# A change to a kernel

A Trainium2 kernel in Tile. Each change is traced through the code before it is run; then its result is given, and at the end why.

## The inputs

From the reference program:

~~~python
D_MODEL = 1024
BATCH = 1
SEQ = 512
DEPTH = 2
GRID_W = 64
CTX_LEN = 256
HEAD_DIM = 64
NA_HEADS = 6
NA_WIN_R = 8
NA_WIN_C = 16
SG_GROUPS = 4
SG_CHUNK = 128
GQA_Q_HEADS = 6
GQA_KV_HEADS = 2
Q_BLOCK = 128
ROPE_THETA = 10000.0
D_A = NA_HEADS * HEAD_DIM
D_B = SG_GROUPS * HEAD_DIM
D_C = GQA_Q_HEADS * HEAD_DIM
D_MIX = D_A + D_B + D_C
D_KV_C = GQA_KV_HEADS * HEAD_DIM
IN_SIZES = (D_A, D_A, D_A, 2 * D_B, D_C, D_KV_C, D_KV_C)
D_IN = 3 * D_A + 2 * D_B + D_C + 2 * D_KV_C
D_FF = int(math.ceil(8 * D_MODEL / 3 / 256)) * 256
N_MOD = 6
ALPHA = (2 * DEPTH) ** 0.25
BETA = (8 * DEPTH) ** -0.25
LN_EPS = 1e-6
kernel_name = "hybrid_na_sgmlp_gqa_deepnorm_prefix"
_drawn_inputs = setup_inputs
def setup_inputs(seed: int = 0) -> dict:
    key = jax.random.key(seed)
    ks = jax.random.split(key, 24)
    n = jax.random.normal
    f = jnp.float32
    return {
        "x": n(ks[0], (BATCH, SEQ, D_MODEL), f),
        "c": n(ks[1], (BATCH, D_MODEL), f),
        "ctx": n(ks[2], (BATCH, CTX_LEN, D_MODEL), f),
        "c_ctx": n(ks[3], (D_MODEL,), f),
        "w_mod": n(ks[4], (DEPTH, D_MODEL, N_MOD * D_MODEL), f) * (0.5 * D_MODEL ** -0.5),
        "b_mod": n(ks[5], (DEPTH, N_MOD * D_MODEL), f) * 0.02,
        "w_in": n(ks[6], (DEPTH, D_MODEL, D_IN), f) * D_MODEL ** -0.5,
        "rpb": n(ks[7], (DEPTH, NA_HEADS, 2 * NA_WIN_R - 1, 2 * NA_WIN_C - 1), f) * 0.02,
        "w_s": n(ks[8], (DEPTH, SG_GROUPS, SG_CHUNK, SG_CHUNK), f) * SG_CHUNK ** -0.5,
        "b_s": n(ks[9], (DEPTH, SG_GROUPS, SG_CHUNK), f) * 0.02,
        "g_sgu": 1.0 + 0.02 * n(ks[10], (DEPTH, D_B), f),
        "g_q": 1.0 + 0.02 * n(ks[11], (DEPTH, HEAD_DIM), f),
        "g_k": 1.0 + 0.02 * n(ks[12], (DEPTH, HEAD_DIM), f),
        "g_out": 1.0 + 0.02 * n(ks[13], (DEPTH, D_MIX), f),
        "w_o": n(ks[14], (DEPTH, D_MIX, D_MODEL), f) * (D_MIX ** -0.5 * BETA),
        "ln1_g": 1.0 + 0.02 * n(ks[15], (DEPTH, D_MODEL), f),
        "ln1_b": 0.02 * n(ks[16], (DEPTH, D_MODEL), f),
        "w_ffn_in": n(ks[17], (DEPTH, D_MODEL, 2 * D_FF), f) * D_MODEL ** -0.5,
        "w_ffn_out": n(ks[18], (DEPTH, D_FF, D_MODEL), f) * (D_FF ** -0.5 * BETA),
        "ln2_g": 1.0 + 0.02 * n(ks[19], (DEPTH, D_MODEL), f),
        "ln2_b": 0.02 * n(ks[20], (DEPTH, D_MODEL), f),
    }
def setup_inputs(seed=0):
    import zlib
    import numpy as np
    out = dict(_drawn_inputs(seed))
    spreads = {}
    factors = {'b_mod': 3.26, 'rpb': 8.0, 'b_s': 8.0, 'g_sgu': 8.0, 'g_q': 8.0, 'g_k': 8.0, 'g_out': 8.0}
    for name, (base, spread) in spreads.items():
        noise = np.random.default_rng([zlib.crc32(name.encode()), seed]).standard_normal(out[name].shape)
        drawn = base * np.exp(spread * noise) if base else spread * noise
        out[name] = jnp.asarray(drawn.astype(out[name].dtype))
    for name, factor in factors.items():
        out[name] = (out[name] * factor).astype(out[name].dtype)
    return out
~~~

## The kernel

This version passes the check below. Parts that the changes do not touch are left out, as marked.

~~~python
import heapq
from contextlib import ExitStack
import numpy as np
import concourse.bass as bass
import concourse.tile as tile
from concourse import mybir
from concourse._compat import with_exitstack
from concourse.masks import make_identity
F32 = mybir.dt.float32
F32R = mybir.dt.float32r
AF = mybir.ActivationFunctionType
ALU = mybir.AluOpType
AX = mybir.AxisListType
PSUM = bass.MemoryType.PSUM
DRAM = bass.MemoryType.DRAM
P = 128
D = 1024
KC = D // P
SEQ = 512
CTX = 256
TOK = SEQ + CTX
NT = TOK // P
NL = SEQ // P
ROWS = 8
COLS = 64
HD = 64
NH = 6
DFF = 2816
NFF = DFF // P
DEPTH = 2
ALPHA = (2 * DEPTH) ** 0.25
EPS = 1e-6
BIG = 1e30
WIN = 256
SPAN = 48 * ROWS
DCP = 63
QA, KA, VA, ZU, ZV, QC, KCOL, VC = 0, 384, 768, 1152, 1408, 1664, 2048, 2176
def head_perm():
    d = np.arange(HD).reshape(2, 2, 16)
    return d.transpose(1, 0, 2).reshape(-1)
# ... lines 41 to 57 left out
N_IN_PIECES = 9
def rope_tables():
    t = np.arange(SEQ)
    f = np.float32
    inv = (1.0 / (f(10000.0) ** (np.arange(16, dtype=f) / f(16)))).astype(f)
    row = (t // COLS).astype(f)
    col = (t % COLS).astype(f)
    ang = np.stack([row[:, None] * inv, col[:, None] * inv], axis=1).astype(f)
    cos = np.cos(ang.astype(np.float64)).astype(f).reshape(SEQ, 32)
    sin = np.sin(ang.astype(np.float64)).astype(f).reshape(SEQ, 32)
    c2 = np.concatenate([cos, cos], axis=1).reshape(NL, P, HD).transpose(1, 0, 2)
    s2 = np.concatenate([sin, -sin], axis=1).reshape(NL, P, HD).transpose(1, 0, 2)
    return np.ascontiguousarray(c2), np.ascontiguousarray(s2)
def window_masks():
    m = np.zeros((3, P, WIN), np.float32)
    for v, (cq0, ck0) in enumerate(((0, 0), (16, 8), (48, 32))):
        cq = cq0 + np.arange(P) // ROWS
        ck = ck0 + np.arange(WIN) // ROWS
        cs = np.clip(cq - 8, 0, COLS - 16)
        ok = (ck[None, :] >= cs[:, None]) & (ck[None, :] < cs[:, None] + 16)
        m[v] = np.where(ok, 0.0, BIG)
    return np.ascontiguousarray(m.transpose(1, 0, 2))
def lay_out(i):
    a = {k: np.asarray(v) for k, v in i.items()}
    L = DEPTH
# ... lines 83 to 113 left out
def bcast_rows(ap, n):
    return bass.AP(tensor=ap.tensor, offset=ap.offset, ap=[[0, P], [1, n]])
class Sched:
    def __init__(self):
        self.t, self.heap, self.n, self.inside, self.polls = 0.0, [], 0, False, []
    def at(self, when, fn):
        heapq.heappush(self.heap, (when, self.n, fn))
        self.n += 1
    def spawn(self, gen, delay=0.0):
        def step():
            d = next(gen, None)
            if d is not None:
                self.at(self.t + d, step)
        self.at(self.t + delay, step)
    def flush(self):
        if self.inside:
            return
        self.inside = True
        for p in self.polls:
            p()
        while self.heap and self.heap[0][0] <= self.t:
            heapq.heappop(self.heap)[2]()
        self.inside = False
    def tick(self, d):
        self.t += d
        self.flush()
    def wait(self, ready):
        while not ready():
            assert self.heap
            self.t = max(self.t, self.heap[0][0])
            self.flush()
    def drain(self):
        self.wait(lambda: not self.heap)
@with_exitstack
def tile_backbone(ctx: ExitStack, tc: tile.TileContext, io, out):
# ... lines 149 to 151 left out
    def pool(es, name, bufs=1, side=None, space=None):
        kw = dict(name=name, bufs=bufs)
        if side:
            kw["side"] = side
        if space is not None:
            kw["space"] = space
        if space != DRAM:
            kw["reuse_waits"] = "tile"
        return es.enter_context(tc.tile_pool(**kw))
# ... lines 161 to 163 left out
    rawp = pool(ctx, "rawp", 2)
    wap = pool(ctx, "wap", 1)
    ident = base.tile([P, P], F32, name="ident")
    make_identity(nc, ident)
    identr = base.tile([P, P], F32R, name="identr")
    nc.vector.tensor_copy(out=identr, in_=ident)
    mhalf = base.tile([P, 8], F32, name="mhalf")
    nc.gpsimd.memset(mhalf, -0.5)
    modT = [base.tile([P, 2, 4, KC], F32, name=f"modT{l}") for l in range(DEPTH)]
    gout = base.tile([P, DEPTH, KC], F32, name="gout")
    bs = base.tile([P, DEPTH, 4], F32, name="bs")
    cc = base.tile([P, 2, KC], F32, name="cc")
    cs = base.tile([P, KC, 32], F32, name="cs")
    wsT = base.tile([P, 4, P], F32, name="wsT")
    gsg = base.tile([P, 256], F32, name="gsg")
    SH1, SC1, SH2, SC2 = range(4)
    g_dram = dram.tile([DEPTH, 2, 2, D], F32, name="g_dram")
    e_dram = dram.tile([ROWS, DEPTH * NH, DCP, ROWS], F32, name="e_dram")
    t_dram = dram.tile([P, DEPTH * NH, SPAN], F32, name="t_dram")
    x_dram = dram.tile([SEQ, D], F32, name="x_dram")
    hp = pool(ctx, "hT")
    xh = hp.tile([P, KC, SEQ], F32R, name="xh")
    xl = hp.tile([P, KC, SEQ], F32R, name="xl")
    ch = hp.tile([P, KC, CTX], F32R, name="ch")
    cl_ = hp.tile([P, KC, CTX], F32R, name="cl")
    ps = {}
    def open_ps():
        ps["es"] = ExitStack()
        ps["acc"] = pool(ps["es"], "acc", 4, space=PSUM)
        ps["big"] = pool(ps["es"], "big", 2, space=PSUM)
    def acc(name, dt=F32):
        return ps["acc"].tile([P, 512], dt, tag="acc", name=name)
    def big(name, dt=F32):
        return ps["big"].tile([P, 1024], dt, tag="big", name=name)
    def copy_act(o, i, scale=1.0):
        nc.scalar.activation(out=o, in_=i, func=AF.Copy, scale=scale)
    def sub(e, o, a, b):
        e.tensor_tensor(out=o, in0=a, in1=b, op=ALU.subtract)
    class Stream:
        def __init__(self):
            self.items, self.raws, self.done, self.live = [], {}, {}, {}
            self.lp = self.cp = 0
            self.dma_t = 0.0
            self.wb = None
            self.free = {"a": 1, "b": 0}
            self.fast = False
            self.next_t = 0.0
            self.in_phase = True
            self.mods = {}
            self.gate = {}
        def open_b(self):
            self.es = ExitStack()
            self.wb = pool(self.es, "wbp", 2)
            self.free["b"] = 2
        def close_b(self):
            assert "b" not in self.live.values()
            self.es.close()
            self.free["b"] = 0
        def load(self):
            while self.lp < len(self.items) and self.lp < self.cp + 2:
                key, src = self.items[self.lp]
                raw = rawp.tile([P, 2048], F32, tag="raw", name="raw")
                dst = raw
                if key[0] == "out":
                    dst = raw.rearrange("p (i n) -> p i n", i=2)
                nc.sync.dma_start(out=dst, in_=src)
                self.dma_t = max(self.dma_t, sd.t + 2.0) + 2.8
                self.raws[key] = (raw, self.dma_t)
                self.lp += 1
        def poll(self, force=False):
            while self.cp < len(self.items):
                key, _ = self.items[self.cp]
                if key not in self.raws:
                    self.load()
                raw, ready = self.raws[key]
                if not force and (ready > sd.t or self.next_t > sd.t):
                    return
                if key[0] == "mod":
# ... lines 242 to 247 left out
                else:
                    b_ok = self.free["b"] and not (key[0] == "o" and self.in_phase)
                    slot = "a" if self.free["a"] else ("b" if b_ok else None)
                    if slot is None:
# ... lines 252 to 259 left out
        def split(self, key, raw, slot):
            self.free[slot] -= 1
            w = (wap if slot == "a" else self.wb).tile([P, 2, 2048], F32R, tag="w", name="w")
            for i in range(2):
                s = slice(1024 * i, 1024 * (i + 1))
                copy_act(w[:, 0, s], raw[:, s])
                e = nc.vector if self.fast else nc.gpsimd
                sub(e, w[:, 1, s], raw[:, s], w[:, 0, s].bitcast(F32))
            self.next_t = sd.t + 2.5
            self.done[key] = w
            self.live[key] = slot
        def get(self, *key):
            while key not in self.done:
                self.poll(force=True)
            w = self.done[key]
            return w[:, 0, :], w[:, 1, :]
        def release(self, *key):
            self.free[self.live.pop(key)] += 1
            del self.done[key]
        def finish_mods(self):
            while self.cp < len(self.items) and self.items[self.cp][0][0] == "mod":
                self.poll(force=True)
    st = Stream()
    IN_ORDER = (2, 3, 1, 0, 6, 7, 8, 5, 4)
    def mod_items(l, grp):
        return [(("mod", l, grp, k), io["w_mod"][l, k * P:(k + 1) * P, grp * 2048:(grp + 1) * 2048]) for k in range(KC)]
    for l in range(DEPTH):
# ... lines 287 to 298 left out
        for g in range(NFF // 2):
            for i in range(2):
                seq.append((("fin", l, 2 * g + i), io["w_ffn_in"][l, 2 * g + i].rearrange("p k a n -> p (k a n)")))
            if g:
                seq.append((("out", l, g - 1), io["w_ffn_out"][l, 2 * (g - 1) * P:2 * g * P, :].rearrange("(i p) n -> p i n", p=P)))
        g = NFF // 2 - 1
        seq.append((("out", l, g), io["w_ffn_out"][l, 2 * g * P:(2 * g + 2) * P, :].rearrange("(i p) n -> p i n", p=P)))
        if l + 1 < DEPTH:
            mods = [m for grp in range(3) for m in mod_items(l + 1, grp)]
# ... lines 308 to 313 left out
        st.items += seq
    sd.polls.append(st.poll)
    def rstd_of(var, n, scale=1.0):
        y = small.tile([P, 4, 8], F32, tag="nw", name="nw")
# ... lines 318 to 332 left out
    def rstd_pool(var, n, scale=1.0):
        y = small.tile([P, 2, 8], F32, tag="pw", name="pw")
        v, r = y[:, 0, 0:n], y[:, 1, 0:n]
        nc.gpsimd.tensor_scalar(out=v, in0=var, scalar1=scale, scalar2=EPS, op0=ALU.mult, op1=ALU.add)
        nc.gpsimd.tensor_tensor(out=r, in0=v, in1=mhalf[:, 0:n], op=ALU.pow)
        return r
    def stats(src, mv, width=D):
        n = max(1, width // 512)
        w = width // n
        s6 = small.tile([P, 2, 6], F32, tag="st", name="st")
        for i in range(n):
            nc.vector.bn_stats(out=s6[:, i, :], in_=src[:, i * w:(i + 1) * w])
        nc.vector.bn_aggr(out=mv, in_=s6[:, 0:n, :].rearrange("p a b -> p (a b)"))
    def make_mod(l, grp, pl, finish):
        state = {"k": 0}
        def step(raw):
            k = state["k"]
            if k == 0:
                state["ps"] = acc("mod_ps")
                state["bm"] = pl.tile([P, 512], F32, tag="bm", name="bm")
# ... lines 353 to 361 left out
            if k == KC - 1:
                rows = pl.tile([P, 512], F32, tag="rows", name="rows")
                nc.vector.tensor_tensor(out=rows, in0=mp, in1=state["bm"], op=ALU.add)
                sd.spawn(tail(rows), 0.8)
        def tail(rows):
# ... lines 367 to 371 left out
            tv = tp.rearrange("p (i j q) -> p j i q", i=4, j=4)
            for half, kd in enumerate(kinds):
                for s in range(2):
                    if isinstance(kd, tuple):
                        nc.vector.tensor_scalar(
                            out=modT[l][:, s, kd[0], :].rearrange("p (j i) -> p j i", j=2),
                            in0=tv[:, 2 * half:2 * half + 2, :, s], scalar1=kd[1], scalar2=None, op0=ALU.add,
                        )
                    else:
                        for jj in range(2):
                            r = 32 * (2 * half + jj) + s
                            nc.gpsimd.dma_start(out=g_dram[l, kd, s:s + 1, jj * 512:(jj + 1) * 512], in_=rows[r:r + 1, :])
            finish()
        return step
    def split_h(tmp, hi, lo, e_hi, e_lo):
        if e_hi is nc.scalar:
            copy_act(hi, tmp)
        else:
            e_hi.tensor_copy(out=hi, in_=tmp)
        sub(e_lo, lo, tmp, hi.bitcast(F32))
    def ht_tile(t, k):
        if t < NL:
            return xh[:, k, t * P:(t + 1) * P], xl[:, k, t * P:(t + 1) * P]
        t -= NL
        return ch[:, k, t * P:(t + 1) * P], cl_[:, k, t * P:(t + 1) * P]
    def mm3(o, lhs, rhs, ks, cost):
        n = len(ks)
        for i, k in enumerate(ks):
            lh, ll = lhs(k)
            rh, rl = rhs(k)
            nc.tensor.matmul(o, lhsT=lh, rhs=rh, start=(i == 0), stop=False)
            nc.tensor.matmul(o, lhsT=lh, rhs=rl, start=False, stop=False)
            nc.tensor.matmul(o, lhsT=ll, rhs=rh, start=False, stop=(i == n - 1))
            sd.tick(3 * cost)
    def to_ht(l, t0, ns, sh, sc, pl):
# ... lines 407 to 409 left out
        for kk in range(KC // 2):
            tp = acc("tr_ps").rearrange("p (i j q) -> p i j q", i=2, j=2)
            tmp = pl.tile([P, 2, 2 * P], F32, tag="htmp", name="htmp")
# ... lines 413 to 426 left out
    def norm_pair(xs, ns, rows, after):
        mv = small.tile([P, 2, 2], F32, tag="mv", name="mv")
# ... lines 429 to 451 left out
    def ln_rows(pl, src, tag, e=None):
        r = pl.tile([P, D], F32, tag=tag, name=tag)
        (e or nc.sync).dma_start(out=r, in_=bcast_rows(src, D))
        return r
# ... lines 456 to 465 left out
    nT = lp1.tile([P, KC, TOK], F32, name="nT")
# ... lines 467 to 471 left out
    for j, t in enumerate(order0):
        xt = s3.tile([P, D], F32, tag="x0", name="x0")
        src = io["x"][t * P:(t + 1) * P, :] if t < NL else io["ctx"][(t - NL) * P:(t - NL + 1) * P, :]
        nc.scalar.dma_start(out=xt, in_=src)
        mv = small.tile([P, 2], F32, tag="mv0", name="mv0")
        stats(xt, mv)
        r = rstd_of(mv[:, 1:2], 1)
        n = sp.tile([P, D], F32, tag="n0", name="n0")
        nc.vector.tensor_scalar(out=n, in0=xt, scalar1=mv[:, 0:1], scalar2=r, op0=ALU.subtract, op1=ALU.mult)
        for kk in range(2):
            tp = acc("tr0_ps").rearrange("p (i q) -> p i q", i=4)
            for i in range(4):
                k = 4 * kk + i
                nc.tensor.transpose(tp[:, i, :], n[:, k * P:(k + 1) * P], ident)
            copy_act(nT[:, 4 * kk:4 * kk + 4, t * P:(t + 1) * P], tp)
    mod_done = {}
    step = make_mod(0, 0, s1, lambda: mod_done.setdefault((0, 0), True))
    raws = []
    for k in range(KC):
        if k < 4:
            raw = s1.tile([P, 2048], F32, tag=f"wm{k}", name=f"wm{k}")
        else:
            raw = rawp.tile([P, 2048], F32, tag="raw", name="raw") if k < 6 else s1.tile([P, 2048], F32, tag=f"wm{k - 6}", name="wm")
        nc.sync.dma_start(out=raw, in_=io["w_mod"][0, k * P:(k + 1) * P, 0:2048])
        raws.append(raw)
        if k >= 5:
            step(raws[k - 5])
# ... lines 499 to 509 left out
    def modulate(s, c0, hh, hl):
        d0 = 0 if s else c0
        for kk in range(KC // 2):
            tmp = lp.tile([P, 2, 2 * P], F32, tag="htmp", name="htmp")
            for i in range(2):
                k = 2 * kk + i
                nc.vector.tensor_scalar(
                    out=tmp[:, i, :], in0=nT[:, k, c0:c0 + CTX], scalar1=modT[0][:, s, SC1, k:k + 1],
                    scalar2=modT[0][:, s, SH1, k:k + 1], op0=ALU.mult, op1=ALU.add,
                )
            d = (slice(None), slice(2 * kk, 2 * kk + 2), slice(d0, d0 + CTX))
            split_h(tmp, hh[d], hl[d], nc.scalar, nc.gpsimd if kk % 2 else nc.vector)
    ready = {}
    def all_modulate():
        for j, (s, c0, hh, hl) in enumerate(((1, SEQ, ch, cl_), (0, 0, xh, xl), (0, CTX, xh, xl))):
            modulate(s, c0, hh, hl)
            ready[(4, 0, 2)[j]] = True
            ready[(5, 1, 3)[j]] = True
            yield 3.5
    sd.spawn(all_modulate())
    def bias_windows():
        rp = io["rpb"]
        for rq in range(ROWS):
            src = bass.AP(tensor=rp.tensor, offset=rp.offset + 7 - rq, ap=[[DCP * 15, DEPTH * NH], [15, DCP], [1, ROWS]])
            nc.gpsimd.dma_start(out=e_dram[rq], in_=src)
            yield 1.5
        src = e_dram.rearrange("q h d k -> q h (d k)")
        for cq in range(16):
            s0 = (15 - cq) * ROWS
            nc.gpsimd.dma_start(out=t_dram[cq * ROWS:(cq + 1) * ROWS], in_=src[:, :, s0:s0 + SPAN])
            yield 1.5
    for l in range(DEPTH):
        full = l == 0
        qtiles = [4, 5, 0, 1, 2, 3] if full else [0, 1, 2, 3]
        tiles = [4, 5, 0, 1, 2, 3]
        nq = len(qtiles)
        mix = ExitStack()
        att = ExitStack()
        onat = pool(mix, "onat", side="right")
        u = onat.tile([P, NT, 256], F32, name="u")
        qT = onat.tile([P, 3, TOK], F32, name="qT")
        oa = qT.rearrange("p c (t d) -> p c t d", t=NT)
        zv = qT.rearrange("p c t -> p (c t)")[:, 0:NT * 256].rearrange("p (t d) -> p t d", t=NT)
        qk = onat.tile([P, NT, 512], F32, name="qk")
        nc.gpsimd.dma_start(out=wsT, in_=io["w_s"][l])
        nc.gpsimd.dma_start(out=gsg, in_=bcast_rows(io["g_sgu"][l], 256))
        def ws(pi):
            hi, lo = st.get("in", l, pi)
            hi = hi.rearrange("p (k n) -> p k n", k=KC)
            lo = lo.rearrange("p (k n) -> p k n", k=KC)
            return lambda k: (hi[:, k, :], lo[:, k, :])
        def natural(w, t):
            o = acc("nat_ps")[:, 0:256]
            mm3(o, lambda k: ht_tile(t, k), w, range(KC), 0.109)
            return o
        def ev_v(t, o):
            v = zv[:, t, :]
            nc.scalar.activation(out=v, in_=o, func=AF.Gelu_apprx_tanh)
            def rest():
                mv = small.tile([P, 2], F32, tag="mv0", name="mv0")
                stats(v, mv, 256)
                r = rstd_pool(mv[:, 1:2], 1)
                nc.vector.tensor_scalar(out=v, in0=v, scalar1=mv[:, 0:1], scalar2=r, op0=ALU.subtract, op1=ALU.mult)
                nc.gpsimd.tensor_tensor(out=v, in0=v, in1=gsg, op=ALU.mult)
                yield None
            sd.spawn(rest(), 0.5)
        wv, wu = ws(2), ws(3)
        for t in (qtiles if full else tiles[2:]):
# ... lines 578 to 590 left out
        kT = adat.tile([P, 3, TOK], F32, name="kT")
        va = adat.tile([P, 9, 384], F32, name="va")
        vc = adat.tile([P, NT, P], F32, name="vc")
        stp = pool(att, "stp", 2, side="right")
        stk = {}
        def stack_a(hd, e_k=None, e_q=None):
            pr, o = hd // 2, (hd % 2) * HD
            a, b = slice(o, o + HD), slice(HD - o, P - o)
            nqt = nq * P
            qh = stp.tile([P, TOK], F32R, tag="Qh", name="qh")
            ql = stp.tile([P, TOK], F32R, tag="Ql", name="ql")
            K = stp.tile([P, TOK], F32R, tag="Ka", name="Ka")
            qs, ks = qT[a, pr, 0:nqt], kT[a, pr, :]
            stk["a", hd] = (qh, ql, K)
            copy_act(K[a], ks)
            sub(e_k or nc.gpsimd, K[b], ks, K[a].bitcast(F32))
            copy_act(qh[a, 0:nqt], qs)
            nc.vector.tensor_copy(out=qh[b, 0:nqt], in_=qs)
            sub(nc.vector, ql[a, 0:nqt], qs, qh[a, 0:nqt].bitcast(F32))
            sub(e_q or nc.gpsimd, ql[b, 0:nqt], qs, qh[a, 0:nqt].bitcast(F32))
        with ExitStack() as es:
            sp = pool(es, "spi", 1, side="right")
            gq = sp.tile([P, 2, HD], F32, name="gq")
            nc.gpsimd.dma_start(out=gq[:, 0, :], in_=bcast_rows(io["g_q"][l], HD))
            nc.gpsimd.dma_start(out=gq[:, 1, :], in_=bcast_rows(io["g_k"][l], HD))
            rc = sp.tile([P, 2, NL, HD], F32, name="rc")
            rsn = sp.tile([P, 2, NL, HD], F32, name="rsn")
# ... lines 618 to 626 left out
            if full:
                mp = pool(es, "modp", 1, side="right")
                for grp in (1, 2):
                    mods_left.append((0, grp))
                    st.mods[0, grp] = make_mod(0, grp, mp, lambda: mods_left.pop())
                sd.spawn(bias_windows(), 4.0)
            def mixing():
                for g in range(4):
                    o = acc("mix_ps")[:, 0:384].rearrange("p (t d) -> p t d", t=NT)[:, 0:nq, :]
                    nc.tensor.matmul(o, lhsT=wsT[:, g, :], rhs=zv[:, 0:nq, g * HD:(g + 1) * HD], start=True, stop=True)
                    sd.t += 0.65
                    ug = u[:, 0:nq, g * HD:(g + 1) * HD]
                    nc.vector.scalar_tensor_tensor(out=ug, in0=o, scalar=bs[:, l, g:g + 1], in1=ug, op0=ALU.add, op1=ALU.mult)
                    yield 1.0
            def rope(t, c0, n, which):
                q = qk[:, t, c0:c0 + n * HD].rearrange("p (h d) -> p h d", h=n)
                if t >= NL:
                    nc.gpsimd.tensor_tensor(out=q, in0=q, in1=gq[:, which:which + 1, :].to_broadcast([P, n, HD]), op=ALU.mult)
                    return
                m1 = sp.tile([P, 4, HD], F32, tag="m1", name="m1")[:, 0:n, :]
                m2 = sp.tile([P, 4, HD], F32, tag="m2", name="m2")[:, 0:n, :]
                nc.gpsimd.tensor_tensor(out=m1, in0=q, in1=rc[:, which, t:t + 1, :].to_broadcast([P, n, HD]), op=ALU.mult)
                nc.gpsimd.tensor_tensor(out=m2, in0=q, in1=rsn[:, which, t:t + 1, :].to_broadcast([P, n, HD]), op=ALU.mult)
                nc.gpsimd.tensor_tensor(out=q[:, :, 0:32], in0=m1[:, :, 0:32], in1=m2[:, :, 32:64], op=ALU.add)
                nc.gpsimd.tensor_tensor(out=q[:, :, 32:64], in0=m1[:, :, 32:64], in1=m2[:, :, 0:32], op=ALU.add)
            def ev_c(t, o, c0):
                sq = sp.tile([P, 256], F32, tag="sq", name="sq")
                nc.scalar.activation(out=sq, in_=o, func=AF.Square)
                ss = small.tile([P, 8], F32, tag="ss", name="ss")
# ... lines 656 to 671 left out
                st.release("in", l, pi)
                if pi == 1:
                    sd.spawn(mixing(), 1.0)
            def transposed(pi, evacs, with_ctx):
                w = ws(pi)
                for c in range(2):
                    sl = slice(c * P, (c + 1) * P)
                    wc = lambda k: tuple(a[:, sl] for a in w(k))
                    pc = None
                    if with_ctx[c]:
                        pc = acc("tc_ps")[:, 0:CTX]
                        mm3(pc, wc, lambda k: (ch[:, k, :], cl_[:, k, :]), range(KC), 0.109)
                    px = acc("tx_ps")
                    mm3(px, wc, lambda k: (xh[:, k, :], xl[:, k, :]), range(KC), 0.216)
                    if c == 1:
                        st.release("in", l, pi)
                    evacs[c](px, pc)
            def col_major(dst, px, scale=1.0):
                nc.scalar.activation(
                    out=dst[:, 0:SEQ].rearrange("p (c r) -> p r c", r=ROWS),
                    in_=px.rearrange("p (r c) -> p r c", r=ROWS), func=AF.Copy, scale=scale,
                )
            def ev_qk(dst, pr, scale):
                def f(px, pc):
                    col_major(dst[:, pr, :], px, scale)
                    if pc is not None:
                        nc.vector.tensor_scalar(out=dst[:, pr, SEQ:TOK], in0=pc, scalar1=scale, scalar2=None, op0=ALU.mult)
                return f
            def v_tiles(vt, starts, dst):
                for b in range(len(starts) // 3):
                    tp = acc("vt_ps").rearrange("p (i q) -> p i q", i=4)
                    for i in range(3):
                        s = starts[3 * b + i]
                        nc.tensor.transpose(tp[:, i, :], vt[:, s:s + P], ident)
                    sd.t += 0.33
                    nc.vector.tensor_copy(out=dst[:, 3 * b:3 * b + 3, :], in_=tp[:, 0:3, :])
                    yield 0.5
            def ev_va(pr):
                def f(px, pc):
                    vt = sp.tile([P, TOK], F32, tag="vt", name="vt")
                    col_major(vt, px)
                    nc.vector.tensor_copy(out=vt[:, SEQ:TOK], in_=pc)
                    sd.spawn(v_tiles(vt, [0, 128, 256, 384, 64, 192, 320, 512, 640], va[:, :, pr * P:(pr + 1) * P]), 0.9)
                return f
            def ev_vc(px, pc):
                vt = sp.tile([P, TOK], F32, tag="vt", name="vt")
                copy_act(vt[:, 0:SEQ], px)
                nc.vector.tensor_copy(out=vt[:, SEQ:TOK], in_=pc)
                sd.spawn(v_tiles(vt, [i * P for i in range(NT)], vc), 0.9)
            transposed(6, (ev_qk(kT, 0, 1.0), ev_qk(kT, 1, 1.0)), (True, True))
            transposed(7, (ev_qk(kT, 2, 1.0), ev_qk(qT, 2, -0.125)), (True, full))
            transposed(8, (ev_qk(qT, 0, -0.125), ev_qk(qT, 1, -0.125)), (full, full))
            sd.at(sd.t + 1.0, lambda: stack_a(0))
            sd.at(sd.t + 8.0, lambda: stack_a(1))
            transposed(5, (ev_va(0), ev_va(1)), (True, True))
            transposed(4, (ev_va(2), ev_vc), (True, True))
            st.finish_mods()
            sd.drain()
            assert not mods_left
        st.close_b()
        ps.pop("es").close()
        wes = ExitStack()
        w1 = pool(wes, "wk1", 1)
        w2 = pool(wes, "wk2", 2)
        w3 = pool(wes, "wk3", 3)
        pes = ExitStack()
        ps["acc"] = pool(pes, "acca", 2, space=PSUM)
        ring = {}
        def open_ring(width, n):
            if "es" in ring:
                ring["es"].close()
            ring["es"] = ExitStack()
            rp = pool(ring["es"], "ring", 1, space=PSUM)
            ring["free"] = [rp.tile([P, width], F32, name=f"ring{i}") for i in range(n)]
        def take():
            return ring["free"].pop(0)
        def give(r):
            ring["free"].append(r)
        open_ring(512, 6)
        tes = ExitStack()
        tp1 = pool(tes, "tabs", 1)
        tbz = tp1.tile([P, 7, WIN], F32, name="tbz")
        nc.gpsimd.memset(tbz[:, 6, :], 0.0)
        def merge_scale(src, width, ts_, pl):
            n = len(ts_)
            ss = small.tile([P, 8], F32, tag="ss", name="ss")
            for i, t in enumerate(ts_):
                sq = pl.tile([P, 384], F32, tag="sq", name="sq")
                so = sq[:, 0:width].rearrange("p (c d) -> p c d", d=P)
                nc.scalar.activation(out=so, in_=src[:, :, t, :], func=AF.Square, accum_out=ss[:, i:i + 1])
            r = rstd_pool(ss[:, 0:n], n, 1.0 / width)
            for i, t in enumerate(ts_):
                o = src[:, :, t, :]
                nc.vector.tensor_scalar(out=o, in0=o, scalar1=r[:, i:i + 1], scalar2=None, op0=ALU.mult)
        def merge_chunk(src, c, k, perm, t0, n):
            hh, hl = (ch, cl_) if t0 >= NL else (xh, xl)
            d0 = (t0 - NL if t0 >= NL else t0) * P
            tp = acc("mg_ps")
            for i in range(n):
                nc.tensor.transpose(tp[:, i * P:(i + 1) * P], src[:, c, t0 + i, :], ident)
            sd.t += n * 0.11
            tmp = w2.tile([P, 512], F32, tag="mtmp", name="mtmp")
            if perm and t0 == 0:
                o_ap = tmp.rearrange("p (r c) -> p c r", r=ROWS)
                i_ap = tp.rearrange("p (c r) -> p c r", r=ROWS)
            else:
                o_ap, i_ap = tmp[:, 0:n * P], tp[:, 0:n * P]
            copy_act(o_ap, i_ap, gout[:, l, k:k + 1])
            split_h(tmp[:, 0:n * P], hh[:, k, d0:d0 + n * P], hl[:, k, d0:d0 + n * P], nc.vector, nc.gpsimd)
        def merge_tile(src, ncn, k0, t, pl, tag):
            hh, hl = (ch, cl_) if t >= NL else (xh, xl)
            d0 = (t - NL if t >= NL else t) * P
            tp = acc("mt_ps").rearrange("p (c q) -> p c q", c=4)
            tmp = pl.tile([P, 4, P], F32, tag=tag, name="mtmp")
            for c in range(ncn):
                nc.tensor.transpose(tp[:, c, :], src[:, c, t, :], ident)
            sd.t += 0.33
            for c in range(ncn):
                copy_act(tmp[:, c, :], tp[:, c, :], gout[:, l, k0 + c:k0 + c + 1])
            split_h(tmp[:, 0:ncn, :], hh[:, k0:k0 + ncn, d0:d0 + P], hl[:, k0:k0 + ncn, d0:d0 + P], nc.vector, nc.gpsimd)
        runs = ((0, NL), (NL, 2)) if full else ((0, NL),)
        ob = u.rearrange("p t (c d) -> p c t d", d=P)
        oc = qk[:, :, 0:384].rearrange("p t (c d) -> p c t d", d=P)
        def table_a(hd):
            traw = tp1.tile([P, SPAN], F32, tag="traw", name="traw")
            nc.gpsimd.dma_start(out=traw, in_=t_dram[:, l * NH + hd, :])
            tb = tbz[:, 3 * (hd % 2):3 * (hd % 2) + 3, :]
            nc.gpsimd.dma_start(out=tb, in_=io["mask"])
            stk["traw", hd] = traw
        def table_b(hd):
            traw = stk["traw", hd]
            tb = tbz[:, 3 * (hd % 2):3 * (hd % 2) + 3, :]
            for v, s0 in enumerate((128, 64, 0)):
                sub(nc.gpsimd, tb[:, v, :], tb[:, v, :], traw[:, s0:s0 + WIN])
        def trans_r(src, lo, n, dst):
            h = n // 2
            r0 = take()
            r1 = take() if r0.shape[1] == 512 else r0[:, 512:1024]
            for d, r in enumerate((r0, r1)):
                tp = r.bitcast(F32R)
                for i in range(h):
                    nc.tensor.transpose(tp[:, i * P:(i + 1) * P], src[:, lo + d * h + i, :], identr)
                sd.t += 0.056 * h
                o, i_ = dst[:, d * h * P:(d + 1) * h * P], r[:, 0:h * P]
                if d == 0:
                    copy_act(o, i_)
                else:
                    nc.vector.tensor_copy(out=o, in_=i_)
            give(r0)
            if r0.shape[1] == 512:
                give(r1)
        def split_k(kv):
            kn = w1.tile([P, NT, P], F32R, tag="qhh", name="kn")
            src = qk[:, :, 384 + kv * HD:384 + (kv + 1) * HD]
            copy_act(kn[:, :, 0:HD], src)
            sub(nc.gpsimd, kn[:, :, HD:P], src, kn[:, :, 0:HD].bitcast(F32))
            stk["s", kv] = kn
        def stack_k(kv):
            K = w1.tile([P, TOK], F32R, tag=f"K{kv}", name=f"K{kv}")
            trans_r(stk["s", kv], 0, NT, K)
            stk["k", kv] = K
        def split_c(hd):
            qn = w1.tile([P, NT, P], F32R, tag="qhh", name="qn")
            qm = w1.tile([P, NT, P], F32R, tag="qll", name="qm")
            src = qk[:, 0:nq, hd * HD:(hd + 1) * HD]
            for dd in range(2):
                sl = slice(dd * HD, (dd + 1) * HD)
                copy_act(qn[:, 0:nq, sl], src)
                sub(nc.gpsimd, qm[:, 0:nq, sl], src, qn[:, 0:nq, sl].bitcast(F32))
            stk["s", hd] = (qn, qm)
        def stack_c(hd, which):
            nm = ("Qh", "Ql")[which]
            q = (stp if hd in (0, 1, 4, 5) else stk["pc"]).tile([P, TOK], F32R, tag=nm, name=nm)
            trans_r(stk["s", hd][which], 0, nq, q)
            stk["c", hd, which] = q
        class Unit:
            def col(self, j):
                return j * P if self.nch <= 4 else (j // 3) * 512 + (j % 3) * P
        units = []
        order = [("a", hd, t) for hd in range(NH) for t in qtiles]
        order += [("c", hd, t) for hd in range(3) for t in qtiles] + [("c", hd, t) for t in qtiles for hd in range(3, 6)]
        for kind, hd, t in order:
            un = Unit()
            un.kind, un.hd, un.t = kind, hd, t
            units.append(un)
        def emit_scores(un):
            t, hd = un.t, un.hd
            mn = small.tile([P, 1], F32, tag="mn", name="mn")
            pt = w3.tile([P, TOK], F32, tag="p", name="p")
            sm = small.tile([P, 1], F32, tag="sm", name="sm")
            if un.kind == "a":
                qh, ql, K = stk["a", hd]
                vs = slice(hd * HD, (hd + 1) * HD)
                if t < NL:
                    segs = ((0, (0, 64, 192, 256)[t], WIN), (WIN, SEQ, CTX))
                    un.vs = [va[:, i, vs] for i in ((0, 1), (4, 5), (5, 6), (2, 3))[t] + (7, 8)]
                    nk = 512
                else:
                    segs = ((0, SEQ, CTX),)
                    un.vs = [va[:, i, vs] for i in (7, 8)]
                    nk = CTX
                un.dst = oa[:, hd // 2, t, (hd % 2) * HD:(hd % 2 + 1) * HD]
            else:
                qh, ql = stk["c", hd, 0], stk["c", hd, 1]
                K = stk["k", hd // 3]
                vs = slice((hd // 3) * HD, (hd // 3 + 1) * HD)
                if t < NL:
                    segs, nk, cks = ((0, 0, 512), (512, 512, 256)), TOK, range(NT)
                else:
                    segs, nk, cks = ((0, SEQ, CTX),), CTX, range(NL, NT)
                un.vs = [vc[:, i, vs] for i in cks]
                un.dst = qk[:, t, hd * HD:(hd + 1) * HD]
            S = take()
            for (s0, k0, n) in segs:
                for m, qq in enumerate((qh, ql)):
                    nc.tensor.matmul(S[:, s0:s0 + n], lhsT=qq[:, t * P:(t + 1) * P], rhs=K[:, k0:k0 + n], start=(m == 0), stop=(m == 1))
            un.S, un.pt, un.sm, un.mn, un.nk, un.nch = S, pt, sm, mn, nk, nk // P
        def emit_min(un):
            t, hd, S, pt, mn = un.t, un.hd, un.S, un.pt, un.mn
            src = S[:, 0:un.nk]
            if un.kind == "a" and t < NL:
                vi = (0, 1, 1, 2)[t]
                tv = tbz[:, 3 * (hd % 2) + vi, :]
                gap = (6 - 3 * (hd % 2) - vi) * WIN
                tap = bass.AP(tensor=tv.tensor, offset=tv.offset, ap=[list(tv.ap[0]), [gap, 2], [1, WIN]])
                nc.vector.tensor_tensor_reduce(
                    out=pt[:, 0:512].rearrange("p (a b) -> p a b", a=2), in0=src.rearrange("p (a b) -> p a b", a=2), in1=tap,
                    op0=ALU.add, op1=ALU.min, scale=1.0, scalar=3.0e38, accum_out=mn,
                )
                src = pt[:, 0:512]
            else:
                nc.vector.tensor_reduce(out=mn, in_=src, axis=AX.X, op=ALU.min)
            un.src = src
        def emit_exp(un):
            nc.scalar.activation(out=un.pt[:, 0:un.nk], in_=un.src, func=AF.Exp, scale=-1.0, bias=un.mn, accum_out=un.sm)
        def emit_trans(un):
            pT = w2.tile([P, NT, P], F32, tag="pT", name="pT")
            for j in range(un.nch):
                c = un.col(j)
                nc.tensor.transpose(un.S[:, c:c + P], un.pt[:, j * P:(j + 1) * P], ident)
            un.pT = pT
        def emit_copy(un):
            half = un.nch // 2
            for d in range(2):
                o = un.pT[:, d * half:(d + 1) * half, :].rearrange("p a b -> p (a b)")
                c = un.col(d * half)
                i_ = un.S[:, c:c + half * P]
                if d == 0:
                    copy_act(o, i_)
                else:
                    nc.vector.tensor_copy(out=o, in_=i_)
            give(un.S)
        def emit_pv(un):
            o = acc("o_ps")
            for i in range(un.nch):
                nc.tensor.matmul(o[:, 0:HD], lhsT=un.pT[:, i, :], rhs=un.vs[i], start=(i == 0), stop=(i == un.nch - 1))
            un.o = o
        def emit_norm(un):
            rs = small.tile([P, 1], F32, tag="rsm", name="rsm")
            nc.vector.reciprocal(out=rs, in_=un.sm)
            nc.vector.tensor_scalar(out=un.dst, in0=un.o[:, 0:HD], scalar1=rs, scalar2=None, op0=ALU.mult)
        nu = len(units)
        jobs = {}
        def at(i, f, *args):
            jobs.setdefault(i, []).append((f, args))
        def close_tabs():
            tes.close()
            stk["pces"] = ExitStack()
            stk["pc"] = pool(stk["pces"], "pcq", 2)
        first_c = NH * nq
        at(-1, table_a, 0)
        at(-1, table_b, 0)
        at(1, table_a, 1)
        at(nq - 3, table_b, 1)
        for hd in range(2, NH):
            b0 = hd * nq
            if hd % 2 == 0:
                at(b0 - 5, stack_a, hd)
            else:
                at(b0 - nq - 2, stack_a, hd)
            at(b0 - nq + 1, table_a, hd)
            at(b0 - 3, table_b, hd)
        for j, (c, (t0, n)) in enumerate([(c, r) for c in range(2) for r in runs]):
            at(5 + 2 * j, merge_chunk, ob, c, 3 + c, False, t0, n)
        at(2, merge_scale, ob, 256, list(range(nq)), w1)
        f = first_c
        at(f - 3 * nq, split_k, 0)
        at(f - 3 * nq + 1, stack_k, 0)
        at(f - 3 * nq + 2, split_k, 1)
        at(f - 3 * nq + 3, stack_k, 1)
        at(f - 2, close_tabs)
        for hd, b0 in enumerate((f - 7, f - 2, f + 1, f + 2 * nq - 4, f + 2 * nq - 1, f + 2 * nq + 1)):
            at(b0, split_c, hd)
            at(b0 + 1, stack_c, hd, 0)
            at(b0 + 2 if hd else b0 + 3, stack_c, hd, 1)
        at(f + 3, merge_scale, oa, 384, list(range(nq)), w1)
        for j, (c, (t0, n)) in enumerate([(c, r) for c in range(3) for r in runs]):
            at(f + 6 + j, merge_chunk, oa, c, c, True, t0, n)
        c3 = f + 3 * nq
        last = []
        for j, t in enumerate(qtiles):
            e = c3 + 3 * j + 2 + 2
            if e + 2 < nu + 1:
                at(e, merge_scale, oc, 384, [t], w1)
                at(e + 2, merge_tile, oc, 3, 5, t, w2, "mtmp")
            else:
                last.append(t)
        def run_jobs(i):
            for f_, args in jobs.pop(i, []):
                f_(*args)
        run_jobs(-1)
        for i in range(2):
            emit_scores(units[i])
            emit_min(units[i])
            emit_exp(units[i])
        for i in range(nu + 1):
            ahead = units[i + 2] if i + 2 < nu else None
            if i + 2 == first_c:
                emit_pv(units[i - 1])
                for un in units[i:i + 2]:
                    emit_trans(un)
                    emit_copy(un)
                open_ring(1024, 3)
                emit_scores(ahead)
            else:
                if ahead:
                    emit_scores(ahead)
                if i < nu and i + 1 != first_c:
                    emit_trans(units[i])
                if i >= 1:
                    emit_pv(units[i - 1])
                if i < nu and i + 1 != first_c:
                    emit_copy(units[i])
            if ahead:
                emit_min(ahead)
                emit_exp(ahead)
            if i >= 1:
                emit_norm(units[i - 1])
            run_jobs(i)
            sd.tick(2.5 if units[min(i, nu - 1)].kind == "c" else 1.8)
        assert not jobs, sorted(jobs)
        stk["pces"].close()
        ring["es"].close()
        pes.close()
        wes.close()
        att.close()
        open_ps()
        st.open_b()
        st.in_phase = False
        xes = ExitStack()
        xp = pool(xes, "xp")
        x = xp.tile([P, NT, D], F32, name="x")
        late = ExitStack()
        lp = pool(late, "late", 2)
        lp3 = pool(late, "late3", 3)
        lp1 = pool(late, "late1", 1)
        streams = (0, 1) if full else (0,)
        G = [ln_rows(lp1, g_dram[l, 0, s], f"g{s}", nc.gpsimd) for s in streams]
        for t in qtiles:
            if full:
                src = io["x"][t * P:(t + 1) * P, :] if t < NL else io["ctx"][(t - NL) * P:(t - NL + 1) * P, :]
            else:
                src = x_dram[t * P:(t + 1) * P, :]
            nc.gpsimd.dma_start(out=x[:, t, :], in_=src)
        rows = [ln_rows(lp1, io["lnp"][l, i], f"l{i}", nc.gpsimd) for i in range(2)]
        mdone = set(qtiles) - set(last)
        def tail_merge():
            for t in last:
                merge_scale(oc, 384, [t], lp)
                yield 3.0
                merge_tile(oc, 3, 5, t, lp, "htmp")
                yield 2.0
                mdone.add(t)
        st.fast = True
        sd.spawn(tail_merge())
        def residual(t, o, c0, n):
            tmp = lp.tile([P, 512], F32, tag="htmp", name="wtmp")[:, 0:n]
            xs_ = x[:, t, c0:c0 + n]
            nc.vector.tensor_tensor(out=tmp, in0=o, in1=G[1 if t >= NL else 0][:, c0:c0 + n], op=ALU.mult)
            nc.vector.scalar_tensor_tensor(out=xs_, in0=xs_, scalar=ALPHA, in1=tmp, op0=ALU.mult, op1=ALU.add)
        def ow(pi):
            hi, lo = st.get("o", l, pi)
            hi = hi.rearrange("p (k n) -> p k n", k=KC)
            lo = lo.rearrange("p (k n) -> p k n", k=KC)
            return lambda k: (hi[:, k, :], lo[:, k, :])
        for pi in range(2):
            w = ow(pi)
            for t in qtiles:
                sd.wait(lambda: t in mdone)
                o = acc("wo_ps")[:, 0:256]
                mm3(o, lambda k: ht_tile(t, k), w, range(KC), 0.109)
                residual(t, o, pi * 256, 256)
            st.release("o", l, pi)
        w2_, w3_ = ow(2), ow(3)
        st.fast = False
        ready2 = {}
        def chain(t0, rows, l_, sh, sc, flags, aff=True):
            ns = [lp3.tile([P, D], F32, tag="n", name="n") for _ in range(2)]
            def after():
                yield from to_ht(l_, t0, ns, sh, sc, lp)
                flags[t0] = flags[t0 + 1] = True
            return norm_pair([x[:, t0 + i, :] for i in range(2)], ns, rows, after)
# ... lines 1074 to 1084 left out
        def ffn_in(g):
# ... lines 1086 to 1089 left out
            for hi, lo in wsx:
                wv_.append((hi.rearrange("p (k a n) -> p k a n", k=KC, a=2), lo.rearrange("p (k a n) -> p k a n", k=KC, a=2)))
            parts = [(ch, cl_, 0, CTX, SEQ, 4)] if full else []
            if g == 0:
# ... lines 1094 to 1097 left out
            for pi, (hh, hl, c0, n, g0, tt) in enumerate(parts):
                if g == 0:
                    sd.wait(lambda: tt in ready2)
                for i, (hi, lo) in enumerate(wv_):
                    ab = []
                    for a in range(2):
                        o = acc("ff_ps")[:, 0:n]
                        mm3(o, lambda k: (hi[:, k, a, :], lo[:, k, a, :]), lambda k: (hh[:, k, c0:c0 + n], hl[:, k, c0:c0 + n]), range(KC), 0.109 * n / 256)
                        ab.append(o)
                    if gg is None:
                        if g == 0:
# ... lines 1109 to 1112 left out
                        gg = (gp.tile([P, 2, TOK], F32R, tag="gh", name="gh"), gp.tile([P, 2, TOK], F32R, tag="gl", name="gl"))
                    if pi == len(parts) - 1:
                        st.release("fin", l, 2 * g + i)
                    sg = lp.tile([P, 512], F32, tag="htmp", name="sg")[:, 0:n]
# ... lines 1117 to 1120 left out
        def ffn_out(gs, gts, fin=None):
            wsx = []
            for g in gs:
                hi, lo = st.get("out", l, g)
                wsx.append((hi.rearrange("p (i n) -> p i n", i=2), lo.rearrange("p (i n) -> p i n", i=2)))
            items = [(j, i) for j in range(len(gs)) for i in range(2)]
            for t in (range(nq) if fin else qtiles):
# ... lines 1128 to 1135 left out
                tmp = lp3.tile([P, D], F32, tag="n", name="ytmp")
# ... lines 1137 to 1146 left out
                def store():
                    for i in range(2):
                        tt = t - 1 + i
                        nc.sync.dma_start(out=out[tt * P:(tt + 1) * P, :], in_=x[:, tt, :])
                    yield None
# ... lines 1152 to 1154 left out
            def spill():
                for i in range(2):
                    tt = t - 1 + i
                    nc.gpsimd.dma_start(out=x_dram[tt * P:(tt + 1) * P, :], in_=x[:, tt, :])
                yield None
# ... lines 1160 to 1162 left out
        NG = NFF // 2
        prev = None
        mods_left = []
        for g in range(NG):
            cur = ffn_in(g)
            if g == 0:
                sd.wait(lambda: len(ready2) == nq)
                for t in qtiles:
                    copy_act(x[:, t, :], x[:, t, :], ALPHA)
                G = [ln_rows(lp1, g_dram[l, 1, s], f"g{s}", nc.gpsimd) for s in streams]
                rows = [ln_rows(lp1, io["lnp"][l, 2 + i], f"l{i}", nc.gpsimd) for i in range(2)]
                if l + 1 < DEPTH:
                    mdp = pool(nf, "modf", 1, side="right")
                    for grp in range(3):
                        mods_left.append((l + 1, grp))
                        st.mods[l + 1, grp] = make_mod(l + 1, grp, mdp, lambda: mods_left.pop())
            if g == NG - 1:
# ... lines 1180 to 1192 left out
_INS = ["x", "ctx", "cc", "w_mod", "b_mod", "w_in", "w_o", "w_ffn_in", "w_ffn_out", "rpb", "w_s", "b_s", "g_sgu", "g_q", "g_k",
        "g_out", "lnp", "cos", "sin", "mask"]
def build(nc, arrays):
    io = {k: nc.dram_tensor(f"in_{k}_dram", arrays[k].shape, F32, kind="ExternalInput").ap() for k in _INS}
    out = nc.dram_tensor("out_dram", (SEQ, D), F32, kind="ExternalOutput").ap()
    with tile.TileContext(nc) as tc:
        tile_backbone(tc, io, out)
def kernel(**inputs):
    import concourse.bacc as bacc
    from concourse.bass_utils import run_bass_kernel_spmd
    arrays = lay_out(inputs)
    nc = bacc.Bacc("TRN2", target_bir_lowering=False, num_devices=1)
    build(nc, arrays)
    r = run_bass_kernel_spmd(nc, [{f"in_{k}_dram": arrays[k] for k in _INS}], core_ids=[0])
    return r.results[0]["out_dram"].reshape(1, SEQ, D)
~~~

## The check

Each version is built for the chip and then run in the instruction-level simulator with its race detector on. The run must end, and the outputs must be finite and agree with the reference within bounds. A version can fail by a data race, a semaphore race, a deadlock, NaN or inf, wrong values, a read of memory that it has not written, or a refusal by the build. The simulator fills memory that was never written with NaN and refuses most reads of bytes that still belong to an earlier tile. Tile gives a tile its slot at its first write; tiles of one tag take their slots in the order in which the code first writes them, while other ready work may be reordered; a deadlock over slots is found when the kernel is built.

## Change 1, to the kernel above

~~~diff
--- before.py
+++ after.py
@@ -733,7 +733,7 @@
         wes = ExitStack()
         w1 = pool(wes, "wk1", 1)
         w2 = pool(wes, "wk2", 2)
-        w3 = pool(wes, "wk3", 3)
+        w4 = pool(wes, "wk4", 4)
         pes = ExitStack()
         ps["acc"] = pool(pes, "acca", 2, space=PSUM)
         ring = {}
@@ -857,7 +857,7 @@
         def emit_scores(un):
             t, hd = un.t, un.hd
             mn = small.tile([P, 1], F32, tag="mn", name="mn")
-            pt = w3.tile([P, TOK], F32, tag="p", name="p")
+            pt = w4.tile([P, TOK], F32, tag="p", name="p")
             sm = small.tile([P, 1], F32, tag="sm", name="sm")
             if un.kind == "a":
                 qh, ql, K = stk["a", hd]
@@ -911,15 +911,13 @@
                 nc.tensor.transpose(un.S[:, c:c + P], un.pt[:, j * P:(j + 1) * P], ident)
             un.pT = pT
         def emit_copy(un):
-            half = un.nch // 2
-            for d in range(2):
-                o = un.pT[:, d * half:(d + 1) * half, :].rearrange("p a b -> p (a b)")
-                c = un.col(d * half)
-                i_ = un.S[:, c:c + half * P]
-                if d == 0:
-                    copy_act(o, i_)
-                else:
-                    nc.vector.tensor_copy(out=o, in_=i_)
+            pT = un.pT.rearrange("p a b -> p (a b)")
+            if un.nch <= 4:
+                copy_act(pT[:, 0:un.nch * P], un.S[:, 0:un.nch * P])
+            else:
+                h = un.nch // 2 * P
+                copy_act(pT[:, 0:h], un.S[:, 0:h])
+                nc.vector.tensor_copy(out=pT[:, h:2 * h], in_=un.S[:, 512:512 + h])
             give(un.S)
         def emit_pv(un):
             o = acc("o_ps")
@@ -941,16 +939,16 @@
         first_c = NH * nq
         at(-1, table_a, 0)
         at(-1, table_b, 0)
-        at(1, table_a, 1)
-        at(nq - 3, table_b, 1)
+        at(-1, table_a, 1)
+        at(0, table_b, 1)
         for hd in range(2, NH):
             b0 = hd * nq
             if hd % 2 == 0:
                 at(b0 - 5, stack_a, hd)
             else:
                 at(b0 - nq - 2, stack_a, hd)
-            at(b0 - nq + 1, table_a, hd)
-            at(b0 - 3, table_b, hd)
+            at(b0 - nq - 2, table_a, hd)
+            at(b0 - 4, table_b, hd)
         for j, (c, (t0, n)) in enumerate([(c, r) for c in range(2) for r in runs]):
             at(5 + 2 * j, merge_chunk, ob, c, 3 + c, False, t0, n)
         at(2, merge_scale, ob, 256, list(range(nq)), w1)
@@ -980,31 +978,41 @@
             for f_, args in jobs.pop(i, []):
                 f_(*args)
         run_jobs(-1)
-        for i in range(2):
-            emit_scores(units[i])
-            emit_min(units[i])
-            emit_exp(units[i])
+        nxt, td = [0], [0]
+        def trans_upto(n):
+            news = units[td[0]:n]
+            for un in news:
+                emit_trans(un)
+            td[0] = max(td[0], n)
+            return news
+        def scores_upto(i):
+            news = []
+            while nxt[0] < nu and nxt[0] <= i + (2 if units[nxt[0]].kind == "c" else 3):
+                if nxt[0] == first_c:
+                    for un in trans_upto(first_c):
+                        emit_copy(un)
+                    open_ring(1024, 3)
+                emit_scores(units[nxt[0]])
+                news.append(units[nxt[0]])
+                nxt[0] += 1
+            return news
+        def rest(news):
+            for un in news:
+                emit_min(un)
+                emit_exp(un)
+        rest(scores_upto(-1))
         for i in range(nu + 1):
-            ahead = units[i + 2] if i + 2 < nu else None
+            fresh = trans_upto(min(i + 1, nu))
             if i + 2 == first_c:
+                for un in fresh:
+                    emit_copy(un)
+                fresh = []
+            news = scores_upto(i)
+            if i >= 1:
                 emit_pv(units[i - 1])
-                for un in units[i:i + 2]:
-                    emit_trans(un)
-                    emit_copy(un)
-                open_ring(1024, 3)
-                emit_scores(ahead)
-            else:
-                if ahead:
-                    emit_scores(ahead)
-                if i < nu and i + 1 != first_c:
-                    emit_trans(units[i])
-                if i >= 1:
-                    emit_pv(units[i - 1])
-                if i < nu and i + 1 != first_c:
-                    emit_copy(units[i])
-            if ahead:
-                emit_min(ahead)
-                emit_exp(ahead)
+            for un in fresh:
+                emit_copy(un)
+            rest(news)
             if i >= 1:
                 emit_norm(units[i - 1])
             run_jobs(i)
~~~

### Trace

**Step 1. Hunks in order.**
- `w3` (`"wk3"`, 3) becomes `w4` (`"wk4"`, 4). Tag `"p"` goes from 3 to 4 slots of [P, 768] F32.
- `emit_scores` takes `pt` from `w4`.
- `emit_copy` uses one ACT copy for `nch <= 4`, and ACT plus DVE for `nch == 6`. It reads `un.S` in PSUM and writes `pT` in SBUF.
- Table jobs for `tbz` and `traw` move earlier.
- The unit loop is rewritten. Scores run 3 ahead for kind "a" and 2 ahead for "c". Transposes come first, and the ring swap moves into `scores_upto`. It touches `ring`, `pT`, `pt`, `mn`, `sm` and `acc`.

**Step 2. Names.** The only printed uses of `w3` were its creation and the `pt` line, and both are renamed. `w3_` is another variable. The nested `rest` takes `news`; the earlier `rest` lives inside `ev_v`. `nxt` and `td` are lists, so the closures can modify them.

**Step 3. Space.** Bytes per partition late in attention:
- printed `base` tiles: 5824
- `rawp`: 16384
- `wap`: 16384
- `hT`: 49152
- `onat`: 27648
- `kT`, `va`, `vc`: 26112
- `stp`: 18432
- `w1`: 1536 + 4·3072 = 13824
- `w2`: 6144 + 4096 = 10240
- `w4`: 4·3072 = 12288
- `pcq`: 12288, larger than `tabs` at 8704

The running sums are 38592, 87744, 115392, 141504, 159936, 173760, 184000, 196288 and 208576. The Trainium skill's SBUF page gives about 208 KiB usable, so about 4,250 bytes remain for `small`. Its printed tags, rounded to 32 bytes, are 128+64+64+32+32+32+32+32+32 = 448 per buffer. Nine buffers would fit. The `small` pool's count is in left-out lines. The sum is tight, but the printed lines show no overflow.

**Step 4. `emit_copy` shapes.** With `nch` 2 or 4, `col(j)` is `j*P`, so columns 0:256 or 0:512 map straight onto `pT`. These stay in one 2 KiB bank. With `nch` 6, `h` = 384; `col(3)` = 512, and the second copy reads 512:896 into `pT` 384:768. Every chunk that `emit_pv` reads is written. Both engines may read PSUM and write F32 to SBUF. In the six-chunk form the two copies read different banks.

**Step 5. Tables, layer 0 (nq = 6).** Job -1 runs `table_a(0)`, `table_b(0)`, `table_a(1)`. The one `traw` slot is read by `table_b(0)` before head 1's load. `table_b(1)` runs at 0.

Head 2 has `table_a` at 4 and `table_b` at 8. Does the load at 4 overwrite head 0's masks too early? Head 0's last unit is 5, and its `emit_min` is written at i = 2. The first table reader of head 2 is unit 14 (t = 0), written at i = 11. Head 3 loads at 10, when head 1's unit 11 was read at i = 8. Head 5 uses 22 and 26; head 3's last unit 23 was read at 20, and unit 32 comes at 29. Both ends hold.

**Step 6. Tables, layer 1 (nq = 4).** Every unit uses a table. Unit 4 is written at i = 1, after `table_b(1)` at 0. Head 2 loads at 2; unit 3 was read at i = 0. `table_b(2)` at 4 precedes unit 8 at i = 5. Head 5 has 14 and 16; unit 20 comes at 17, and head 3's unit 15 was read at 12. `traw` alternates a, b throughout. The margin is one iteration, but program order is right.

**Step 7. Q and K stacks.** Even heads stack at `b0 - 5`, odd at `b0 - nq - 2`, and first scores come at `b0 - 3`. In layer 1 head 2 stacks at 3 and is read at 5. Its slot belonged to head 0, last read at i = 0. `stack_c(0, 1)` is at f-4 and unit f at f-2. `stack_c(1, 0)` at f-1 takes head 5's slot, last read at f-4. `oa` aliases `qT`: head 2's first norm in layer 1 is at 9, after `stack_a(3)` at 6, whose printed `qs` names that chunk.

**Step 8. Ring, kind "a".** The prologue emits units 0, 1, 2. At i = 0 unit 0 is transposed and unit 3 takes a fourth tile before `give(un.S)`. A middle trip i = 20 holds 20 to 23, four of six. When jobs run three are held, so `trans_r` can take two. `pt` holds at most i+1 to i+3 after `trans(i)`, within four slots.

**Step 9. The swap, layer 0, first_c = 36.** At i = 32 unit 35 is scored. At i = 33 unit 33 is transposed and copied, and no score is due. At i = 34 unit 34 is transposed and copied, then `scores_upto(34)` meets 36. It transposes and copies 35, calls `open_ring(1024, 3)` and scores 36. All six old tiles were given back. At i = 35, `units[36:36]` is empty and 37 is scored. `stack_c(1, 0)` takes the third tile and returns it. At i = 36 unit 38 takes the third before `copy(36)` returns one. `pop(0)` never meets an empty list. Two `acca` banks plus six ring banks make eight.

**Step 10. Is `pT` overcommitted there?** `w2` gives two slots. `pT(33)` was written at i = 33, `pT(34)` and `pT(35)` at i = 34, and only afterwards comes `emit_pv(units[i - 1])`, the reader of `pT(33)`. The earlier code put that line first. So `copy(35)` waits for `pv(33)`, which stands later in the code.

Is there a cycle? `pv(33)` needs `pT(33)`, `va` and an `acc` slot. The slot's earlier holders are `o(31)`, normed at i = 32, and `o(32)`, normed at i = 33. None of these needs `copy(35)`, the new ring or unit 36. `scores(36)` waits on the old ring, hence on `copy(35)`, but `pv(33)` uses other PSUM. Slots are given at first write and other ready work may move ahead, so `pv(33)` can go before the blocked scores. The chain pv(33), copy(35), scores(36) has no return edge. It would hang only if PE kept strict code order.

**Step 11. `sm` and `mn`.** `exp(i+3)` precedes `norm(i-1)`, so five `sm` tiles are live against four before. The buffer count is unseen. With four, `exp(i+3)` waits for `norm(i-1)`, which follows from `pv(i-1)` and already written copies. That too is acyclic.

**Step 12. Ends.** At i = 72, `trans_upto(72)` returns nothing and `nxt < nu` stops scoring; `pv(71)` and `norm(71)` follow. All moved jobs have keys from -1 to 26, so `assert not jobs` holds. Layer 1 swaps at i = 22 the same way.

**Step 13. Weighing.** No value fault appears. The riskiest new access is the write of `pT(35)` ahead of `emit_pv(units[33])`. It is closed by `o = acc("o_ps")` and `lhsT=un.pT[:, i, :]`, which depend on nothing blocked. A build-time slot deadlock is the leading alternative, then space. The forecast is a pass, with those two doubts.

Verdict before the run: it passes the check (chance of passing: 71 in 100).

### Result

The version deadlocked.

~~~text
DeadlockException: Deadlock detected!
Tile raw_4345 (needed by I-4346, InstDMACopy from kernel.py::229) is waiting for a slot of tag 'raw' (without tag= or offset=, a tile's tag is its name) of pool 'rawp' (bufs=2); all of that tag's slots are held by raw_1775, raw_2025.
Tile pT_3100 (needed by I-3105, InstActivation from kernel.py::199) is waiting for a slot of tag 'pT' (without tag= or offset=, a tile's tag is its name) of pool 'wk2' (bufs=2); all of that tag's slots are held by pT_3080, pT_3094.
If the tiles on a line above must be live at the same time, raise bufs= for their tag or give some of them another tag.
  line 1213, in kernel: build(nc, arrays)
  line 1206, in build: with tile.TileContext(nc) as tc:
~~~

## Trying a fix

Step 10 found this: pT_3080, pT_3094 and pT_3100 are units 33 to 35, or 21 to 23, in two wk2 slots. I-3105, the last copy, needs emit_pv(units[i - 1]), written behind scores awaiting the old ring. Its reordering escape failed; swap-time pv must come first. The raw line likely follows.

~~~diff
--- before.py
+++ after.py
@@ -1005,9 +1005,10 @@
             fresh = trans_upto(min(i + 1, nu))
             if i + 2 == first_c:
+                emit_pv(units[i - 1])
                 for un in fresh:
                     emit_copy(un)
                 fresh = []
             news = scores_upto(i)
-            if i >= 1:
+            if i >= 1 and i + 2 != first_c:
                 emit_pv(units[i - 1])
             for un in fresh:
~~~

At the swap the reader of the oldest pT now stands before the last old-ring copy and the first new-ring scores, as in the passing kernel, so the cycle closes even under strict PE order. Each pv is still written once, and its acc slot is free because unit i - 3 was normed. Buffers are unchanged. Doubts left are SBUF space, five live sm tiles and faults later than this swap; none forms a visible cycle, so a pass is likely. Chance of passing: 86 in 100.

The patched version passed the check.

The run bears out the order named in the cause: with the reader first, both layers build and pass, though not on a chip. It does not show why the scheduler never reached that reader. The patch cures the fault and keeps the deeper score lead; at the swap trip alone, `emit_pv` no longer follows the new scores. A third `pT` slot would cost 3072 of step 3's about 4,250 bytes, before `small`, and is untried.

## Why change 1 failed

The deciding rule comes from the message and the stated slot order: the third tile of a two-slot tag waits for a release, so the freeing reader must not depend on work behind that wait. Stated freedom to reorder does not guarantee that it is placed in time where PE keeps strict code order. The original kernel was protected because `emit_pv(units[i - 1])` opened its swap branch, before both copies and `open_ring(1024, 3)`.

On a chip. The build stops while the instructions are being ordered, so no program exists and nothing reaches a chip.

The trace in hindsight. Step 10 found the place, counted three tiles against two slots and noted that the earlier code put the reader first. It then closed the case with "The chain pv(33), copy(35), scores(36) has no return edge", assuming the scheduler would lift `pv(33)` over the blocked scores. It named the condition for a hang itself, "only if PE kept strict code order", and set it aside without a line to support that. Step 13 repeats that closure, with "depend on nothing blocked", and falls with it.

The diff gave the warning: the removed branch ran `emit_pv(units[i - 1])` first, while the new `scores_upto(i)` hides a copy and the ring swap inside a call placed before it. Step 13 ranked the right failure second but forecast a pass. The space sum of step 3, the table schedule of steps 5 and 6 and the trips of step 9 hold, and the patched version passed with them unchanged.

To carry over. When a rewritten pipeline moves writes of a tag ahead of the reader that frees its oldest tile, count the live tiles at the phase switch against `bufs`. If the count exceeds it, a PSUM pool swap depends on the blocked write and PE keeps strict code order, do not rely on the scheduler to bring the reader forward.
